# Precomputing the S5 rotation tables in phase 1 through a DRAM buffer, with re-paced table generators

A Trainium2 kernel in Tile, reviewed for correctness before it was run.

## The reference

~~~python
import math
import jax, jax.numpy as jnp
from jax import lax
import numpy as np
D_MODEL = 1024
BATCH = 1
SEQ = 2048
DEPTH = 1
D_MIX = D_MODEL
ATTN_WIDTH = D_MIX // 2
SSM_WIDTH = D_MIX - ATTN_WIDTH
QK_NOPE_DIM = 128
QK_ROPE_DIM = 64
V_HEAD_DIM = 128
N_ATTN_HEADS = ATTN_WIDTH // V_HEAD_DIM
Q_RANK = D_MODEL // 4
KV_RANK = D_MODEL // 8
ROPE_THETA = 10000.0
Q_BLOCK = 128
SSM_GROUP_CH = 16
SSM_GROUPS = SSM_WIDTH // SSM_GROUP_CH
SSM_STATE = 64
DT_MIN = 1e-3
DT_MAX = 1e-1
EPS = 1e-6
SPLITS = (Q_RANK, KV_RANK, QK_ROPE_DIM, ATTN_WIDTH, SSM_WIDTH, SSM_WIDTH)
D_IN = sum(SPLITS)
kernel_name = "hymba_mla_s5_sandwich_encoder"
def _rms_norm(x, g):
    xf = x.astype(jnp.float32)
    y = xf * lax.rsqrt(jnp.mean(xf * xf, axis=-1, keepdims=True) + EPS)
    return (y * g.astype(jnp.float32)).astype(x.dtype)
def _rope_tables(positions, dim):
    inv_freq = ROPE_THETA ** (-jnp.arange(0, dim, 2, dtype=jnp.float32) / dim)
    ang = positions.astype(jnp.float32)[..., None] * inv_freq
    return jnp.cos(ang), jnp.sin(ang)
def _apply_rope(t, cos, sin):
    tf = t.astype(jnp.float32)
    t1, t2 = jnp.split(tf, 2, axis=-1)
    return jnp.concatenate([t1 * cos - t2 * sin, t1 * sin + t2 * cos], axis=-1).astype(t.dtype)
def _mla_attention(z_q, z_kv, z_kr, positions, q_norm_g, w_uq, kv_norm_g, w_ukv):
    bsz, seq, _ = z_q.shape
    q = (_rms_norm(z_q, q_norm_g) @ w_uq).reshape(bsz, seq, N_ATTN_HEADS, QK_NOPE_DIM + QK_ROPE_DIM)
    q_nope, q_rope = q[..., :QK_NOPE_DIM], q[..., QK_NOPE_DIM:]
    kv = (_rms_norm(z_kv, kv_norm_g) @ w_ukv).reshape(bsz, seq, N_ATTN_HEADS, QK_NOPE_DIM + V_HEAD_DIM)
    k_nope, v = kv[..., :QK_NOPE_DIM], kv[..., QK_NOPE_DIM:]
    cos, sin = _rope_tables(positions, QK_ROPE_DIM)
    q_rope = _apply_rope(q_rope, cos[:, :, None, :], sin[:, :, None, :])
    k_rope = _apply_rope(z_kr, cos, sin)
    n_blocks = seq // Q_BLOCK
    scale = (QK_NOPE_DIM + QK_ROPE_DIM) ** -0.5
    def to_blocks(t):
        return t.reshape(bsz, n_blocks, Q_BLOCK, *t.shape[2:]).swapaxes(0, 1)
    def attend_block(args):
        qn, qr = args
        s = (jnp.einsum('bqhd,bkhd->bhqk', qn, k_nope, preferred_element_type=jnp.float32)
             + jnp.einsum('bqhr,bkr->bhqk', qr, k_rope, preferred_element_type=jnp.float32))
        p = jax.nn.softmax(s * scale, axis=-1).astype(v.dtype)
        return jnp.einsum('bhqk,bkhd->bqhd', p, v)
    o = lax.map(attend_block, (to_blocks(q_nope), to_blocks(q_rope)))
    return o.swapaxes(0, 1).reshape(bsz, seq, N_ATTN_HEADS * V_HEAD_DIM)
def _diag_scan_op(e_i, e_j):
    a_i, b_i = e_i
    a_j, b_j = e_j
    return a_j * a_i, a_j * b_i + b_j
def _s5_bidirectional(u, lam_re, lam_im, log_dt, b_re, b_im, c_re, c_im, d_skip):
    bsz, seq, _ = u.shape
    u_t = u.astype(jnp.float32).reshape(bsz, seq, SSM_GROUPS, SSM_GROUP_CH).transpose(1, 0, 2, 3)
    u_c = u_t.astype(jnp.complex64)
    y = jnp.zeros_like(u_t)
    for direction, reverse in ((0, False), (1, True)):
        lam = lax.complex(jnp.minimum(lam_re[direction].astype(jnp.float32), -1e-4),
                          lam_im[direction].astype(jnp.float32))
        dt = jnp.exp(log_dt[direction].astype(jnp.float32))[:, None]
        lam_bar = jnp.exp(lam * dt)
        b = lax.complex(b_re[direction].astype(jnp.float32), b_im[direction].astype(jnp.float32))
        b_bar = ((lam_bar - 1.0) / lam)[..., None] * b
        c = lax.complex(c_re[direction].astype(jnp.float32), c_im[direction].astype(jnp.float32))
        bu = jnp.einsum('sbgh,gph->sbgp', u_c, b_bar)
        a = jnp.broadcast_to(lam_bar, (seq, 1, SSM_GROUPS, SSM_STATE))
        _, h = lax.associative_scan(_diag_scan_op, (a, bu), reverse=reverse, axis=0)
        y = y + jnp.real(jnp.einsum('sbgp,ghp->sbgh', h, c))
    y = y + d_skip.astype(jnp.float32).reshape(SSM_GROUPS, SSM_GROUP_CH) * u_t
    return y.transpose(1, 0, 2, 3).reshape(bsz, seq, SSM_WIDTH).astype(u.dtype)
def setup_inputs(seed: int = 0) -> dict:
    key = jax.random.key(seed)
    ks = jax.random.split(key, 24)
    f32 = jnp.float32
    L, G, P, H = DEPTH, SSM_GROUPS, SSM_STATE, SSM_GROUP_CH
    def nrm(k, shape, std):
        return jax.random.normal(k, shape, f32) * std
    def gain(k, n):
        return 1.0 + 0.05 * jax.random.normal(k, (L, n), f32)
    x = jax.random.normal(ks[0], (BATCH, SEQ, D_MODEL), f32)
    inc = jax.random.randint(ks[1], (BATCH, SEQ), 1, 3, dtype=jnp.int32)
    positions = jnp.cumsum(inc, axis=1, dtype=jnp.int32) - 1
    n_idx = jnp.arange(P, dtype=f32)
    lam_re = -0.5 + 0.01 * jax.random.normal(ks[2], (L, 2, G, P), f32)
    lam_im = math.pi * n_idx + 0.01 * jax.random.normal(ks[3], (L, 2, G, P), f32)
    log_dt = jax.random.uniform(ks[4], (L, 2, G), f32, math.log(DT_MIN), math.log(DT_MAX))
    return {
        "x": x,
        "positions": positions,
        "pre_norm_g": gain(ks[5], D_MODEL),
        "w_in": nrm(ks[6], (L, D_MODEL, D_IN), D_MODEL ** -0.5),
        "q_norm_g": gain(ks[7], Q_RANK),
        "w_uq": nrm(ks[8], (L, Q_RANK, N_ATTN_HEADS * (QK_NOPE_DIM + QK_ROPE_DIM)), Q_RANK ** -0.5),
        "kv_norm_g": gain(ks[9], KV_RANK),
        "w_ukv": nrm(ks[10], (L, KV_RANK, N_ATTN_HEADS * (QK_NOPE_DIM + V_HEAD_DIM)), KV_RANK ** -0.5),
        "attn_out_g": gain(ks[11], ATTN_WIDTH),
        "s5_lam_re": lam_re,
        "s5_lam_im": lam_im,
        "s5_log_dt": log_dt,
        "s5_b_re": nrm(ks[12], (L, 2, G, P, H), (2.0 * H) ** -0.5),
        "s5_b_im": nrm(ks[13], (L, 2, G, P, H), (2.0 * H) ** -0.5),
        "s5_c_re": nrm(ks[14], (L, 2, G, H, P), (2.0 * P) ** -0.5),
        "s5_c_im": nrm(ks[15], (L, 2, G, H, P), (2.0 * P) ** -0.5),
        "s5_d": nrm(ks[16], (L, SSM_WIDTH), 1.0),
        "w_glu": nrm(ks[17], (L, SSM_WIDTH, SSM_WIDTH), SSM_WIDTH ** -0.5),
        "b_glu": nrm(ks[18], (L, SSM_WIDTH), 0.02),
        "ssm_out_g": gain(ks[19], SSM_WIDTH),
        "w_out": nrm(ks[20], (L, D_MIX, D_MODEL), D_MIX ** -0.5),
        "post_norm_g": gain(ks[21], D_MODEL),
    }
def reference(x, positions, pre_norm_g, w_in, q_norm_g, w_uq, kv_norm_g, w_ukv, attn_out_g,
              s5_lam_re, s5_lam_im, s5_log_dt, s5_b_re, s5_b_im, s5_c_re, s5_c_im, s5_d,
              w_glu, b_glu, ssm_out_g, w_out, post_norm_g):
    split_points = list(np.cumsum(SPLITS)[:-1])
    for l in range(DEPTH):
        h = _rms_norm(x, pre_norm_g[l])
        z = h @ w_in[l]
        z_q, z_kv, z_kr, g_attn, u_ssm, g_ssm = jnp.split(z, split_points, axis=-1)
        attn = _mla_attention(z_q, z_kv, z_kr, positions, q_norm_g[l], w_uq[l], kv_norm_g[l], w_ukv[l])
        attn = _rms_norm(attn, attn_out_g[l]) * jax.nn.silu(g_attn)
        ssm = _s5_bidirectional(u_ssm, s5_lam_re[l], s5_lam_im[l], s5_log_dt[l], s5_b_re[l], s5_b_im[l],
                                s5_c_re[l], s5_c_im[l], s5_d[l])
        ssm = jax.nn.gelu(ssm)
        ssm = ssm * jax.nn.sigmoid(ssm @ w_glu[l] + b_glu[l])
        ssm = _rms_norm(ssm, ssm_out_g[l]) * jax.nn.silu(g_ssm)
        mixed = jnp.concatenate([attn, ssm], axis=-1) @ w_out[l]
        x = x + _rms_norm(mixed, post_norm_g[l])
    return x
_drawn_inputs = setup_inputs
def setup_inputs(seed=0):
    import zlib
    import numpy as np
    out = dict(_drawn_inputs(seed))
    spreads = {}
    factors = {'s5_lam_re': 200.0,
     'b_glu': 8.0,
     'ssm_out_g': 9.221,
     'q_norm_g': 4.24,
     'attn_out_g': 4.163,
     's5_log_dt': 22.216,
     's5_b_re': 29.328,
     's5_b_im': 29.008,
     's5_c_re': 29.104,
     's5_c_im': 29.056,
     's5_lam_im': 8.0}
    for name, (base, spread) in spreads.items():
        noise = np.random.default_rng([zlib.crc32(name.encode()), seed]).standard_normal(out[name].shape)
        drawn = base * np.exp(spread * noise) if base else spread * noise
        out[name] = __import__('jax').numpy.asarray(drawn.astype(out[name].dtype))
    for name, factor in factors.items():
        out[name] = (out[name] * factor).astype(out[name].dtype)
    return out
~~~

## The kernel before

This version passed the check below.

Parts that the change does not touch are left out, as marked.

~~~python
import math
from contextlib import ExitStack
import numpy as np
import concourse.bass as bass
import concourse.tile as tile
from concourse import mybir
from concourse.masks import make_identity
from concourse._compat import with_exitstack
F32 = mybir.dt.float32
F32R = mybir.dt.float32r
BF16 = mybir.dt.bfloat16
I32 = mybir.dt.int32
AF = mybir.ActivationFunctionType
ALU = mybir.AluOpType
AX = mybir.AxisListType
PSUM = bass.MemoryType.PSUM
DRAM = bass.MemoryType.DRAM
P = 128
SEQ = 2048
DM = 1024
KD = DM // P
NT = SEQ // P
NH = 4
QR = 256
ROPE = 64
HALF = ROPE // 2
NZ = 448
NG = 32
GH = 16
T = 8
NC = SEQ // T
EPS = 1e-6
SCALE = (128 + 64) ** -0.5
MAGIC = 1.5 * 2.0 ** 23
TWO_PI = 2.0 * math.pi
# ... lines 36 to 40 left out
LN2_2 = float(np.float32(math.log(2.0) - LN2_1))
GELU_C = math.sqrt(2.0 / math.pi)
GELU_A = 0.044715
BUDGET = 1800
MANUAL = {mybir.EngineType.PE, mybir.EngineType.Activation, mybir.EngineType.DVE, mybir.EngineType.Pool, mybir.EngineType.SP}
def f32(a):
    return a.bitcast(F32)
class Metered:
    def __init__(self, eng):
        self.eng, self.n = eng, 0
    def __getattr__(self, name):
        f = getattr(self.eng, name)
        def call(out, *a, **k):
            self.n += 60 + math.prod(out.shape[1:])
            return f(out, *a, **k)
        return call
class Scratch:
    def __init__(self, pool, shape, tag):
        self.pool, self.shape, self.tag = pool, list(shape), tag
    def __call__(self):
        n = math.prod(self.shape[1:])
        t = self.pool.tile([P, 32 if n <= 32 else 512], F32, tag=self.tag, name=self.tag)[:, :n]
        return t.rearrange("p (a b) -> p a b", b=self.shape[2]) if len(self.shape) == 3 else t
def reduce_angle(eng, sc, out, ang):
    k = sc()
# ... lines 66 to 73 left out
def sincos(eng, sc, sin_out, cos_out, r):
# ... lines 75 to 81 left out
    yield
    s2 = sc()
    eng.scalar_tensor_tensor(s2, a, 1.0, r, ALU.add, ALU.mult)
    c = [(-1.0) ** n / math.factorial(2 * n) for n in range(1, 8)]
    eng.tensor_scalar(a, z, c[6], None, ALU.mult)
# ... lines 87 to 89 left out
    yield
    eng.scalar_tensor_tensor(sin_out, a, 1.0, s2, ALU.add, ALU.mult)
    yield
    eng.scalar_tensor_tensor(cos_out, s2, -0.5, s2, ALU.mult, ALU.mult)
    eng.tensor_scalar(cos_out, cos_out, 1.0, None, ALU.add)
    yield
def exp_of(eng, sc, pool, out, x):
# ... lines 97 to 108 left out
    e = pool.tile(sc.shape, I32, tag="expi", name="expi")
# ... lines 110 to 113 left out
def bc(ap, dims):
    return ap.to_broadcast(dims)
@with_exitstack
def tile_hymba(ctx, tc, x, pos, inv_freq, pre_g, w_in, q_g, w_uqT, w_uqr, kv_g, w_ukT, w_uv, attn_g,
# ... lines 118 to 121 left out
    V, A, G, PE, SP = nc.vector, nc.scalar, nc.gpsimd, nc.tensor, nc.sync
    xv = x.rearrange("(c s) d -> s c d", s=NT)
    ov = out.rearrange("(c s) d -> s c d", s=NT)
    dram = ctx.enter_context(tc.tile_pool(name="dram", bufs=1, space=DRAM))
    con = ctx.enter_context(tc.tile_pool(name="con", bufs=1))
    sm = ctx.enter_context(tc.tile_pool(name="sm", bufs=4))
    u_d = dram.tile([8, NG // 4, 2, 4 * GH, P], F32, tag="u_d", name="u_d")
    g_d = dram.tile([NT, P, 8, P], F32, tag="g_d", name="g_d")
    z_d = dram.tile([NT, P, NZ], F32, tag="z_d", name="z_d")
    o_d = dram.tile([NT, P, NH, P], F32, tag="o_d", name="o_d")
    y_d = dram.tile([8, NG // 4, 2, 4 * GH, P], F32, tag="y_d", name="y_d")
    k_d = dram.tile([NG, GH, 2 * T + 1, GH], F32, tag="k_d", name="k_d")
    ident = con.tile([P, P], F32, tag="ident", name="ident")
    make_identity(nc, ident)
    nhalf = con.tile([P, 4], F32, tag="nhalf", name="nhalf")
    G.memset(nhalf, -0.5)
    kvg = con.tile([P, 1], F32, tag="kvg", name="kvg")
    kvgs = con.tile([P, 1], F32, tag="kvgs", name="kvgs")
    qg = con.tile([P, 2], F32, tag="qg", name="qg")
    qgs = con.tile([P, 2], F32, tag="qgs", name="qgs")
    preg = con.tile([P, KD], F32, tag="preg", name="preg")
# ... lines 143 to 147 left out
    def rsqrt_of(ss, n, scale, eps=EPS):
        v = sm.tile([P, n], F32, tag=f"rv{n}", name="rv")
        r = sm.tile([P, n], F32, tag=f"rr{n}", name="rr")
        V.tensor_scalar(v, ss, scale, eps, ALU.mult, ALU.add)
        G.tensor_tensor(r, v, nhalf[:, :n], ALU.pow)
        return r
    def split(hi, lo, src, scale=None):
        if scale is None:
# ... lines 156 to 164 left out
    midp = ctx.enter_context(tc.tile_pool(name="mid", bufs=1, side="right"))
    ropec = midp.tile([P, NT, HALF], F32, tag="ropec", name="ropec")
    ropes = midp.tile([P, NT, 2, HALF], F32, tag="ropes", name="ropes")
    F, n_tab = {}, 0
    for nm, m in ([("qr", T), ("qi", T)] + [(f"bt{i}", GH) for i in range(3)] + [("br", GH), ("bi", GH)]
                  + [(f"ct{i}", GH) for i in range(3)] + [(f"aa{i}", 16) for i in range(4)]
                  + [("bc", 16), ("bs", 16), ("rt", 1)]):
        F[nm] = 4 * n_tab, m
        n_tab += m
    tab_d = dram.tile([P, NG // 4, 4 * n_tab], F32, tag="tab_d", name="tab_d")
    ph1, ph1a, ph1b, ph1g = (ExitStack() for _ in range(4))
    def pool(st, name, bufs, **kw):
        return st.enter_context(tc.tile_pool(name=name, bufs=bufs, reuse_waits="tile", **kw))
    wp = {"z": pool(ph1a, "wpa", 1)}
    wp["u"] = wp["z"]
    stg = pool(ph1, "stg", 8, side="right")
    jp = pool(ph1, "jp", 1, side="right")
    hp = pool(ph1, "hp", 1, side="right")
    hh = hp.tile([P, KD, 2, P], F32R, tag="hh", name="hh")
    hl = hp.tile([P, KD, 2, P], F32R, tag="hl", name="hl")
    wp["gs"] = pool(ph1, "wpc", 1, side="right")
    wp["ga"] = pool(ph1g, "wpb", 1, side="right")
    s5t = pool(ph1g, "s5t", 7, side="right")
    xp = pool(ph1b, "xp", 2, side="right")
    s5p = pool(ph1b, "s5p", 1, side="right")
    psT = pool(ph1, "psT", 2, space=PSUM)
    psZ = pool(ph1, "psZ", 5, space=PSUM)
    psK = pool(ph1, "psK", 1, space=PSUM)
    BLK = [("z", 0, NZ), ("u", 960, 512), ("ga", 448, 512), ("gs", 1472, 512)]
    wh, wl = {}, {}
    def load_raw(nm, c0, n, k):
        ring, tag = (stg, "st") if k % 4 == 3 else (s5t, "sc")
        raw = ring.tile([P, 512], F32, tag=tag, name=f"raw_{nm}{k}")
        SP.dma_start(raw[:, :n], w_in[k * P:(k + 1) * P, c0:c0 + n])
        return raw
    def split_w(nm, n, k, raw):
        if nm not in wh:
            wh[nm] = wp[nm].tile([P, KD, n], F32R, tag=f"wh_{nm}", name=f"wh_{nm}")
            wl[nm] = wp[nm].tile([P, KD, n], F32R, tag=f"wl_{nm}", name=f"wl_{nm}")
# ... lines 204 to 207 left out
    def load_x(s):
        xt = xp.tile([P, DM], F32, tag="xt", name=f"xt{s}")
        SP.dma_start(xt, xv[s])
        return xt
    def norm_x(xt):
        junk = jp.tile([P, DM], BF16, tag="junk", name="junk")
        ss = sm.tile([P, 1], F32, tag="ss", name="ss")
# ... lines 215 to 217 left out
    def turn(xt, t):
        pts = []
        for j in range(2):
            pt = psT.tile([P, 4, P], F32, tag="pt", name="pt")
            for k in range(4):
                PE.transpose(pt[:, k, :], xt[:, (4 * j + k) * P:(4 * j + k + 1) * P], ident)
            pts.append(pt)
        for j in range(2):
            split(hh[:, 4 * j:4 * j + 4, t, :], hl[:, 4 * j:4 * j + 4, t, :], pts[j])
    def gemm(nm, n, t, between=None):
        ps = psZ.tile([P, 512], F32, tag="z", name=f"z_{nm}")
        for k in range(KD):
            if k == 5 and between:
                between()
            mm3(ps[:, :n], hh[:, k, t, :], hl[:, k, t, :], wh[nm][:, k, :], wl[nm][:, k, :], k == 0, k == KD - 1)
        return ps
    def do_z(s, between=None):
        ps = gemm("z", NZ, s % 2, between)
        z = stg.tile([P, 512], F32, tag="st", name="zst")
        A.activation(z[:, :NZ], ps[:, :NZ], AF.Copy)
        junk = jp.tile([P, DM], BF16, tag="junk", name="junk")
        ss = sm.tile([P, 2], F32, tag="ss2", name="ss2")
        A.activation(junk[:, :256], z[:, 0:256], AF.Square, accum_out=ss[:, 0:1])
        A.activation(junk[:, 256:384], z[:, 256:384], AF.Square, accum_out=ss[:, 1:2])
        v = sm.tile([P, 2], F32, tag="rv2", name="rv")
        r = sm.tile([P, 2], F32, tag="rr2", name="rr")
# ... lines 244 to 249 left out
    def gemm_t(nm, half):
        ps = psZ.tile([P, 2, 2, P], F32, tag="z", name=f"z_{nm}")
        for j in range(2):
            w = slice((2 * half + j) * P, (2 * half + j + 1) * P)
            for k in range(KD):
                mm3(ps[:, j].rearrange("p t c -> p (t c)"), wh[nm][:, k, w], wl[nm][:, k, w],
                    hh[:, k].rearrange("p t c -> p (t c)"), hl[:, k].rearrange("p t c -> p (t c)"), k == 0, k == KD - 1)
        return ps
    def do_u(s, half):
        ps = gemm_t("u", half)
        st = stg.tile([P, 2, 2, P], F32, tag="st", name="ust")
# ... lines 261 to 265 left out
    def do_gate(s, nm, half, k):
        ps = gemm_t(nm, half)
        t = stg.tile([P, 2, 2, P], F32, tag="tt", name="tt", bufs=2)
        A.activation(t, ps, AF.Tanh, scale=0.5)
        st = stg.tile([P, 2, 2, P], F32, tag="st", name="gst")
# ... lines 271 to 273 left out
    VM = Metered(V)
    def rope_tables():
        pi = s5p.tile([P, NT], I32, tag="pi", name="pi")
        pf = s5p.tile([P, NT], F32, tag="pf", name="pf")
        SP.dma_start(pi, pos)
        V.tensor_copy(pf, pi)
        inv = s5p.tile([P, HALF], F32, tag="inv", name="inv")
# ... lines 281 to 283 left out
        d = [P, NT, HALF]
        VM.tensor_tensor(ang, bc(pf.unsqueeze(2), d), bc(inv.unsqueeze(1), d), ALU.mult)
        yield from reduce_angle(VM, sc, r, ang)
        yield from sincos(VM, sc, ropes[:, :, 1, :], ropec, r)
        VM.tensor_scalar(ropes[:, :, 0, :], ropes[:, :, 1, :], -1.0, None, ALU.mult)
    def s5_params():
        e = VM
        sc = Scratch(s5t, [P, NG], "scs")
        def new(tag, m=1):
            return s5p.tile([P, NG] + ([m] if m > 1 else []), F32, tag=tag, name=tag)
        def store(nm, ap):
            o, m = F[nm]
            G.dma_start(tab_d[:, :, o:o + 4 * m], ap.rearrange("p (q g) m -> p q (g m)", g=4))
        def neg(src, m):
            t_ = Scratch(s5t, [P, NG, m], "sc")()
            e.tensor_scalar(t_, src, -1.0, None, ALU.mult)
            return t_
        lr, li, ld = new("lr"), new("li"), new("ld")
        SP.dma_start(lr, lam_re)
        SP.dma_start(li, lam_im)
        for d in range(2):
            SP.dma_start(ld[64 * d:64 * d + 64, :], bc(log_dt[d:d + 1, :], [64, NG]))
        e.tensor_scalar(lr, lr, -1e-4, None, ALU.min)
        dt, a, b, r1, rT = new("dt"), new("pa"), new("pb"), new("r1"), new("rT")
        yield from exp_of(e, sc, s5t, dt, ld)
        yield
        e.tensor_tensor(a, lr, dt, ALU.mult)
        e.tensor_tensor(b, li, dt, ALU.mult)
        mag, cs, sn = new("mag"), new("cs"), new("sn")
        yield from exp_of(e, sc, s5t, mag, a)
        e.tensor_scalar(a, a, float(T), None, ALU.mult)
        yield from exp_of(e, sc, s5t, rT, a)
        store("rt", rT.unsqueeze(2))
        yield
        yield from reduce_angle(e, sc, r1, b)
        yield from sincos(e, sc, sn, cs, r1)
        yield
        lbr, lbi = new("lbr"), new("lbi")
# ... lines 322 to 347 left out
        while n < T:
            d = [P, NG, n]
            pr, pi_ = bc(wr[:, :, n:n + 1], d), bc(wi[:, :, n:n + 1], d)
            sr, si = wr[:, :, 1:n + 1], wi[:, :, 1:n + 1]
# ... lines 352 to 361 left out
            yield
        sg = Scratch(s5t, [P, NG, GH], "sc")
        for nm, w in (("qr", wr), ("qi", wi)):
            q = Scratch(s5t, [P, NG, T], "sc")()
            G.tensor_copy(q[0:64], w[0:64, :, 0:T])
            G.tensor_copy(q[64:P], w[64:P, :, 0:T][:, :, ::-1])
# ... lines 368 to 370 left out
        e.tensor_scalar(t, r1, float(T), None, ALU.mult)
        yield from reduce_angle(e, sc, phi, t)
        e.tensor_scalar(t, phi, 2.0, None, ALU.mult)
        yield from reduce_angle(e, sc, ph2, t)
        e.tensor_scalar(t, phi, 32.0, None, ALU.mult)
        yield from reduce_angle(e, sc, ph32, t)
        idx = {nm: s5p.tile([P, 16], F32, tag="idx" + nm, name="idx") for nm in "ab"}
        for nm, pat in (("b", [[1, 16]]), ("a", [[0, 2], [1, 8]])):
            G.iota(idx[nm], pat, base=0, channel_multiplier=0, allow_small_or_imprecise_dtypes=True)
        ep_r, ep_i = new("epr"), new("epi")
        d3 = [P, NG, 16]
        sp = Scratch(s5t, d3, "sc")
        for nm, src in (("b", ph2), ("a", ph32)):
# ... lines 384 to 387 left out
            ang, rr = sp(), sp()
            ix = bc(idx[nm].unsqueeze(1), d3)
            e.tensor_tensor(ang, bc(hi.unsqueeze(2), d3), ix, ALU.mult)
            yield from reduce_angle(e, sp, rr, ang)
            e.tensor_tensor(ang, bc(lo.unsqueeze(2), d3), ix, ALU.mult)
            yield
            e.tensor_tensor(rr, rr, ang, ALU.add)
            yield
            if nm == "a":
                e.tensor_tensor(rr[:, :, 8:16], rr[:, :, 8:16], bc(phi.unsqueeze(2), [P, NG, 8]), ALU.add)
                r0, rr = rr, sp()
                yield from reduce_angle(e, sp, rr, r0)
            so, co = sp(), sp()
            yield from sincos(e, sp, so, co, rr)
            if nm == "a":
                e.tensor_copy(ep_r, co[:, :, 8])
# ... lines 404 to 406 left out
            if nm == "b":
                store("bs", so)
                store("bc", co)
            else:
                store("aa3", so)
                store("aa2", co)
                store("aa1", neg(so, 16))
                store("aa0", neg(co, 16))
            yield
        br, bi = new("br", GH), new("bi", GH)
        d = [P, NG, GH]
        def cm(orr, oi, ar, ai, xr_, xi_):
            ar, ai = bc(ar.unsqueeze(2), d), bc(ai.unsqueeze(2), d)
            t1 = sg()
            e.tensor_tensor(orr, xr_, ar, ALU.mult)
# ... lines 422 to 434 left out
        SP.dma_start(rawi, b_im)
        yield from wait_steps(2)
        yield from cm(br, bi, fr, fi, rawr, rawi)
        store("br", br)
        store("bi", bi)
        yield
        x1, x2 = sg(), sg()
        yield from cm(x1, x2, ep_r, ep_i, br, bi)
        store("bt1", x1)
        store("bt2", x2)
# ... lines 445 to 448 left out
        store("bt0", neg(x2, GH))
        yield from wait_steps(2)
        pc = psK.tile([P, 4, P], F32, tag="k", name="pc")
        rawn = neg(rawi, GH)
        yield from wait_steps(1)
        for n in range(4):
            w = slice(8 * n, 8 * n + 8)
# ... lines 456 to 458 left out
        dsk = s5p.tile([P, 4], F32, tag="dsk", name="dsk")
        SP.dma_start(dsk, s5_d)
        yield from wait_steps(2)
        cst = Scratch(s5t, [P, 4, P], "sc")()
        for n in range(4):
# ... lines 464 to 468 left out
        x1, x2 = sg(), sg()
        yield from cm(x1, x2, lbr, lbi, rawr, rawi)
        store("ct0", x1)
        store("ct2", neg(x1, GH))
        store("ct1", neg(x2, GH))
        yield
    def tables():
        yield from rope_tables()
        yield from s5_params()
    gen = tables()
    def wait_steps(n):
        for _ in range(n):
            VM.n += BUDGET
            yield
    def step():
        VM.n -= BUDGET
        while VM.n < 0 and next(gen, "end") != "end":
            pass
    def blocks(s):
        pair = [(do_u, (s, 0)), (do_u, (s, 1)), (do_gate, (s, "ga", 0, 0)), (do_gate, (s, "ga", 1, 2)),
                (do_gate, (s, "gs", 0, 4)), (do_gate, (s, "gs", 1, 6))]
        x1 = xs[1]
# ... lines 491 to 494 left out
    def absorbed():
        uq = [s5t.tile([P, 512], F32, tag="sc", name=f"uqT{j}") for j in range(2)]
        ukT = s5t.tile([P, 512], F32, tag="sc", name="ukT")
# ... lines 498 to 502 left out
        for k in range(2):
            pw = psZ.tile([P, 512], F32, tag="z", name="pw")
            for h in range(NH):
                o = (h % 2) * 256 + k * P
                PE.matmul(pw[:, h * P:(h + 1) * P], uq[h // 2][:, o:o + P], ukT[:, h * P:(h + 1) * P], start=True, stop=True)
            pws.append(pw)
        yield
        raw = stg.tile([P, 2, 256], F32, tag="st", name="rawq")
# ... lines 511 to 516 left out
    xt = xp.tile([P, DM], F32, tag="xt", name="xt0")
# ... lines 518 to 523 left out
    ss = sm.tile([P, 2], F32, tag="ss2", name="ss")
    junk = jp.tile([P, DM], BF16, tag="junk", name="junk")
    for j, c in enumerate(halves):
        A.activation(junk[:, c], xt[:, c], AF.Square, accum_out=ss[:, j:j + 1])
    v, r = (sm.tile([P, 1], F32, tag=f"r{x_}1", name=f"r{x_}") for x_ in "vr")
# ... lines 529 to 540 left out
    for s in range(0, NT, 2):
        last = s + 2 == NT
        blk = blocks(s)
        for n in range(4 if last else 8):
            next(blk)
            if s == 0 and n == 0:
                load_w(*BLK[1])
                small_consts()
            if not last and n == 0:
                xs = [load_x(s + 2), load_x(s + 3)]
            if s == 0 and n in (1, 2):
                load_w(*BLK[1 + n])
            if not last and n in ((4, 5) if s == 0 else (1, 2)):
                norm_x(xs[n - (4 if s == 0 else 1)])
            if n == 7 and s == 0:
                turn(xs[0], 0)
            elif n >= 6 and s > 0:
                turn(xs[n - 6], n - 6)
            if s > 0:
                step()
    assert next(gen, "end") == "end"
    ph1b.close()
    ph1a.close()
    ph2, ph2s, ph2q, s5x = (ExitStack() for _ in range(4))
    vp = pool(ph2, "vp", 1)
    kn_h = vp.tile([P, NT, P], F32R, tag="kn_h", name="kn_h")
    kn_l = vp.tile([P, NT, P], F32R, tag="kn_l", name="kn_l")
    wuv = vp.tile([P, 512], F32, tag="wuv", name="wuv")
# ... lines 569 to 572 left out
    kT_h = kp.tile([P, SEQ], F32R, tag="kT_h", name="kT_h")
    kT_l = kp.tile([P, SEQ], F32R, tag="kT_l", name="kT_l")
    krS = kp.tile([P, SEQ], F32R, tag="krS", name="krS")
    def keys(q):
        t4 = slice(4 * q, 4 * q + 4)
        c = slice(q * 512, q * 512 + 512)
        zk = stg.tile([P, 4, P], F32, tag="st", name="zk")
        zr = stg.tile([P, 4, 2, HALF], F32, tag="st", name="zr")
# ... lines 581 to 583 left out
        kr2 = stg.tile([P, 4, 2, ROPE], F32, tag="st", name="kr2")
        kab = stg.tile([P, 2, 4, 2, HALF], F32, tag="tt", name="kab", bufs=2)
        V.tensor_tensor(kab[:, 0], zr, bc(ropec[:, t4, :].unsqueeze(2), [P, 4, 2, HALF]), ALU.mult)
        G.tensor_tensor(kab[:, 1], zr[:, :, ::-1, :], ropes[:, t4], ALU.mult)
        d2 = [P, 4, 2, ROPE]
        G.tensor_tensor(kr2, bc(kab[:, 0].rearrange("p s a b -> p s (a b)").unsqueeze(2), d2),
                        bc(kab[:, 1].rearrange("p s a b -> p s (a b)").unsqueeze(2), d2), ALU.add)
        A.activation(kn_h[:, t4, :], zk, AF.Copy)
        yield
        pt = psT.tile([P, 512], F32, tag="pt", name="ptk")
# ... lines 594 to 598 left out
        pr = psZ.tile([P, 512], F32, tag="z", name="ptr")
# ... lines 600 to 605 left out
    def load_zq(b):
        zqs[b] = qt_p.tile([P, 2, QR], F32, tag="zq", name="zq")
        SP.dma_start(zqs[b], z_d[2 * b:2 * b + 2, :, 0:QR].rearrange("s c d -> c s d"))
    def qprep(b, ps_pool, tg):
# ... lines 610 to 614 left out
        pt = ps_pool.tile([P, 512], F32, tag=tg, name="ptq")
# ... lines 616 to 620 left out
        zh = qt_p.tile([P, 2, 256], F32R, tag="zh", name="zh")
        zl = qt_p.tile([P, 2, 256], F32R, tag="zl", name="zl")
# ... lines 623 to 628 left out
        def nope(h):
            qo[h] = qp.tile([P, 4, 256], F32R, tag="qo", name=f"qo{b}_{h}")
            ps = ps_pool.tile([P, 512], F32, tag=tg, name="psq")[:, 0:256]
# ... lines 632 to 638 left out
        def rope(t):
            s = 2 * b + t
            ps = ps_pool.tile([P, 512], F32, tag=tg, name="psr")
# ... lines 642 to 647 left out
            ta = qt_p.tile(d, F32, tag="ta", name="ta")
            tb = qt_p.tile(d, F32, tag="tb", name="tb")
            V.tensor_tensor(ta, pv, bc(ropec[:, s, :].unsqueeze(1).unsqueeze(1), d), ALU.mult)
            V.tensor_tensor(tb, pv[:, :, ::-1, :], bc(ropes[:, s, :, :].unsqueeze(1), d), ALU.mult)
            q2 = qt_p.tile([P, NH, 2, ROPE], F32, tag="qd", name="qd", bufs=2)
            d2 = [P, NH, 2, ROPE]
            G.tensor_tensor(q2, bc(ta.rearrange("p h a b -> p h (a b)").unsqueeze(2), d2),
                            bc(tb.rearrange("p h a b -> p h (a b)").unsqueeze(2), d2), ALU.add)
            qd.append(q2)
            yield
        def rope_turn(t):
            pt = ps_pool.tile([P, NH, P], F32, tag=tg, name="ptr2")
# ... lines 660 to 668 left out
        for p_ in (rope(0), rope(1), nope(0), nope(1), nope(2), nope(3), rope_turn(0), rope_turn(1)):
            yield from p_
        return qo
    def both(*gens):
        out, live = [None] * len(gens), list(range(len(gens)))
        while live:
            for i in list(live):
                try:
                    next(gens[i])
                except StopIteration as e:
                    out[i] = e.value
# ... lines 680 to 700 left out
    wab_h = qt_p.tile([P, 2, 512], F32R, tag="wab_h", name="wab_h")
    wab_l = qt_p.tile([P, 2, 512], F32R, tag="wab_l", name="wab_l")
    wqr_h = qt_p.tile([P, 2, 256], F32R, tag="wqr_h", name="wqr_h")
    wqr_l = qt_p.tile([P, 2, 256], F32R, tag="wqr_l", name="wqr_l")
# ... lines 705 to 728 left out
    def q0run():
        qo0.append((yield from q0))
    both(q0run())
    ph1.close()
    s1 = pool(s5x, "s1", 1, side="right")
    s2 = pool(s5x, "s2", 1, side="right")
    psP = pool(ph2, "psP", 2, space=PSUM)
    psA = pool(ph2, "psA", 1, space=PSUM)
# ... lines 737 to 740 left out
    Gt = [s1.tile([P, 2 * NC + 2], F32, tag=f"G{i}", name=f"G{i}") for i in range(2)]
    Xm = [s1.tile([P, 2, NC], F32, tag=f"X{i}", name=f"X{i}") for i in range(2)]
    Bm = [s1.tile([P, 4, 2, 32], F32, tag=f"Bm{i}", name=f"Bm{i}") for i in range(2)]
# ... lines 744 to 746 left out
    def s5_load(q):
        tb = s1.tile([P, 4 * n_tab], F32, tag="tab", name=f"tab{q}", bufs=2)
        SP.dma_start(tb, tab_d[:, q, :])
        def fld(nm, n=1):
            o, m = F[nm]
            ap = tb[:, o:o + 4 * m * n]
            return ap.rearrange("p (r g m) -> p g r m", r=n, g=4) if n > 1 else ap.rearrange("p (g m) -> p g m", g=4)
        f = dict(qr=fld("qr"), qi=fld("qi"), bt=fld("bt0", 3), bb=fld("br", 2), ct=fld("ct0", 3), aa=fld("aa0", 4),
                 bc=fld("bc"), bs=fld("bs"), rt=fld("rt"), v=[])
        S5[q] = f
    def u_load(q):
        f = S5[q]
        f["u"] = s1.tile([P, 2, 4, P], F32, tag="u4", name=f"u4_{q}")
# ... lines 760 to 762 left out
    U = [s1.tile([P, 2, 4, P], F32R, tag=f"u{x_}", name=f"u{x_}") for x_ in "hl"]
    M = [s1.tile([P, 4, P], F32R, tag=f"m{x_}", name=f"m{x_}") for x_ in "hl"]
# ... lines 765 to 775 left out
    def ops4(tile_, q_r, q_i, c1, c2):
        d = [P, 2, T, GH]
        def q4(q):
            return bc(q.unsqueeze(1).unsqueeze(3), d)
        def c4(c):
            return bc(c.unsqueeze(2), d)
        return tile_.rearrange("p a (s h) -> p a s h", h=GH), q4(q_r), c4(c1), q4(q_i), c4(c2)
    def two(eng, tile_, tmp, *o):
        t4, q1, c1, q2, c2 = ops4(tile_, *o)
        eng.tensor_tensor(t4, q1, c1, ALU.mult)
        eng.tensor_tensor(ops4(tmp, *o)[0], q2, c2, ALU.mult)
    def v_build(q, i):
        f = S5[q]
        vt = s2.tile([P, 2, P], F32, tag="v", name="v", bufs=6)
        tmp = s2.tile([P, 2, P], F32, tag="tmp", name="tmp", bufs=2)
        two(G if q else V, vt, tmp, f["qr"][:, i, :], f["qi"][:, i, :], f["ct"][:, i, 0:2, :], f["ct"][:, i, 1:3, :])
        f["v"].append(vt)
        yield
        (G if q else V).tensor_tensor(vt, vt, tmp, ALU.add)
# ... lines 795 to 798 left out
    def k_build(q):
        f = S5[q]
        bm = Bm[q % 2]
        pk = psM.tile([P, 512], F32, tag="m", name="pk")
# ... lines 803 to 806 left out
        ks = s2.tile([P, P], F32, tag="ks", name="ks")
# ... lines 808 to 813 left out
        m3 = s1.tile([P, 4, P], F32, tag="m3", name="m3")
# ... lines 815 to 818 left out
    def in_time(t):
        return t.rearrange("p r (c a) -> p r a c", a=2)
    def of_tiles(t):
        return t.rearrange("p r (a c) -> p r a c", a=2)
    def group(g):
        q, i = divmod(g, 4)
        f = S5[q]
        uh, ul = (t_[:, :, i] for t_ in U)
        wt = s2.tile([P, 2, P], F32, tag="w", name="w")
        tmp = s2.tile([P, 2, P], F32, tag="tmp", name="tmp", bufs=2)
# ... lines 829 to 831 left out
        G.tensor_tensor(wt, wt, tmp, ALU.add)
        yield "pre"
        yield "post"
        t3 = s2.tile([P, 3, 16, 16], F32, tag="t3", name="t3", bufs=2)
        t3b = s2.tile([P, 2, 16, 16], F32, tag="t3b", name="t3b")
        d = [P, 2, 16, 16]
        def b4(t):
            return bc(t[:, i, :].unsqueeze(1).unsqueeze(1), d)
        G.tensor_tensor(t3[:, 0:2], bc(f["aa"][:, i, 1:3, :].unsqueeze(3), d), b4(f["bc"]), ALU.mult)
        G.tensor_tensor(t3b, bc(f["aa"][:, i, 0:2, :].unsqueeze(3), d), b4(f["bs"]), ALU.mult)
        yield "pre"
        yield "post"
        G.tensor_tensor(t3[:, 0:2], t3[:, 0:2], t3b, ALU.add)
        t3 = t3.rearrange("p a b c -> p a (b c)")
        yield "pre"
        pw = psM.tile([P, 512], F32, tag="m", name="pw2")
        for ri in range(2):
            PE.transpose(pw[:, ri * P:(ri + 1) * P], wt[:, ri, :], ident)
        wh_, wl_ = (s2.tile([P, 256], F32R, tag=x_, name=x_) for x_ in ("wTh", "wTl"))
        split(wh_, wl_, pw[:, 0:256])
        yield "post"
        A.activation(t3[:, 2, :], t3[:, 0, :], AF.Copy, scale=-1.0)
        yield "pre"
        yield "post"
        yield "pre"
        px = psM.tile([P, 2, NC], F32, tag="m", name="px")
        for ri in range(2):
            w = slice(ri * P, (ri + 1) * P)
            mm3(px[:, ri, :], wh_[:, w], wl_[:, w], uh, ul, True, True)
        yield "post"
        d = [P, 2, NC]
        co, si = bc(t3[:, 1:2, :], d), t3[:, ::-2, :]
        ta = s2.tile(d, F32, tag="ta", name="ta")
        tb = s2.tile(d, F32, tag="tb", name="tb")
        V.tensor_tensor(ta, px, co, ALU.mult)
        V.tensor_tensor(tb, px[:, ::-1, :], si, ALU.mult)
        yield "pre"
        yield "post"
        xm, gt = Xm[g % 2], Gt[g % 2]
        V.tensor_tensor(in_time(xm), of_tiles(ta), of_tiles(tb), ALU.add)
        yield "pre"
        yield "post"
# ... lines 874 to 882 left out
        hc = s2.tile(d, F32, tag="hc", name="hc")
        tb2 = s2.tile(d, F32, tag="tb2", name="tb2")
# ... lines 885 to 893 left out
        py = psY.tile([P, 2, P], F32, tag="y", name="py")
        mm3(py, M[0][:, i, :], M[1][:, i, :], uh, ul, True, False)
        yield "post"
        yield "pre"
# ... lines 898 to 901 left out
        if i == 0:
            f["y"] = s1.tile([P, 2, 4, P], F32, tag="y4", name=f"y4_{q}")
        A.activation(f["y"][:, :, i, :], py, AF.Copy)
        if i == 3:
            for s8 in range(8):
                SP.dma_start(y_d[s8, q].rearrange("a (g h) c -> h (a g) c", g=4),
                             f["y"][s8 * GH:(s8 + 1) * GH].rearrange("h a g c -> h (a g) c"))
        yield "end"
    S5_0 = 3
    START = [S5_0]
    for g_ in range(NG):
        START.append(START[-1] + (6 if g_ in (20, 21) else 7))
    PLACE = {t_: (g_, t_ - START[g_]) for g_ in range(NG) for t_ in range(START[g_], START[g_ + 1])}
    V_AT = [0, 1, 3, 4]
    live, extra = [], []
    def s5_pre(t):
        if t == -1:
            s5_load(0)
            u_load(0)
            extra.append(u_split(0, 0))
        if t in V_AT:
            extra.append(v_build(0, V_AT.index(t)))
        if t == 1:
            extra.append(b_build(0))
        if t == V_AT[3] + 2:
            extra.append(k_build(0))
        g, o = PLACE.get(t, (-1, 0))
        if g >= 0:
            q, i = divmod(g, 4)
            if o == 0:
                live.append(group(g))
                if i == 0 and q < 7:
                    s5_load(q + 1)
            if i == 1 and o == 3:
                extra.append(u_split(q, 1))
            if i == 1 and o == (4 if q == 0 else 0):
                extra.append(m_split(q))
            if q > 0 and i == 0 and o == 1:
                extra.append(k_build(q))
            if q < 7:
                if i == 1 and o == 5:
                    u_load(q + 1)
                if o == 5:
                    extra.append(v_build(q + 1, i))
                if i == 2 and o == 4:
                    extra.append(b_build(q + 1))
                if i == 3 and o == 4:
                    extra.append(u_split(q + 1, 0))
        for x_ in list(extra):
            if next(x_, "end") == "end":
                extra.remove(x_)
        for x_ in live:
            next(x_)
    def s5_post(t):
        for x_ in list(live):
            if next(x_) == "end":
                live.remove(x_)
    def scores(qo, st, i):
# ... lines 960 to 962 left out
        ps = psS.tile([P, 512], F32, tag="s", name="sc")
# ... lines 964 to 970 left out
    def expo(st, i):
        qt, kb = i % 2, i // 2
        e = ep.tile([P, 512], F32, tag="e", name="e")
        A.activation(e, st.pop("s"), AF.Exp, bias=st["nm"][:, qt, kb:kb + 1], accum_out=st["L"][:, qt, kb:kb + 1])
        st["e"][qt, kb] = e
    def stats(st):
        nm, L = st["nm"], st["L"]
        d = [P, 2, 4]
        m = sm.tile([P, 2], F32, tag="m", name="m")
        V.tensor_reduce(m, nm, AX.X, ALU.min)
        f = sm.tile(d, F32, tag="f", name="f")
# ... lines 982 to 986 left out
        t = sm.tile([P, 2], F32, tag="lt", name="lt")
# ... lines 988 to 1000 left out
    def transp(st, j, tail=None):
        pt = (psX if tail and j % 3 == 2 else psP).tile([P, 2, 2, P], F32, tag="p", name="pt2")
# ... lines 1003 to 1007 left out
        if tail is None:
            hi = pp.tile([P, 512], F32R, tag="phi", name="phi")
            lo = pp.tile([P, 512], F32R, tag="plo", name="plo")
        else:
            hi = pp.tile([P, 512], F32R, tag="phi" if j % 2 else "plo", name="phi")
            lo = ep.tile([P, 512], F32R, tag="e", name="plo")
# ... lines 1014 to 1017 left out
    def av(st, j):
        if j == 0:
            st["av"] = psA.tile([P, 256], F32, tag="av", name="av")
# ... lines 1021 to 1028 left out
        if j == 7:
            st["avs"] = op.tile([P, 256], F32, tag="avs", name="avs", bufs=1)
            A.activation(st["avs"], st["av"], AF.Copy)
    def unit_out(b, h, st):
        ps = psQ.tile([P, 512], F32, tag="q", name="po")[:, 0:256]
        PE.matmul(ps, wuv[:, h * P:(h + 1) * P], st["avs"], start=True, stop=True)
        o = op.tile([P, 2, P], F32, tag="o", name="o")
# ... lines 1036 to 1039 left out
    def out_weights():
# ... lines 1041 to 1043 left out
        def load_w3(n):
            raws.append(rawp.tile([P, DM], F32, tag="raw", name="raw"))
# ... lines 1046 to 1052 left out
        ga = wp3.tile([P, KD], F32, tag="ga", name="ga")
        SP.dma_start(ga[:, 0:4], attn_g)
        SP.dma_start(ga[:, 4:8], ssm_g)
        halfc = wp3.tile([P, 1], F32, tag="halfc", name="halfc")
        G.memset(halfc, 0.5)
        hb = wp3.tile([P, 4], F32, tag="hb", name="hb")
        SP.dma_start(hb, b_glu)
        ones = wp3.tile([P, 1], F32, tag="ones", name="ones")
        G.memset(ones, 1.0)
        wg_h = wp3.tile([P, 4, 512], F32R, tag="wg_h", name="wg_h")
        wg_l = wp3.tile([P, 4, 512], F32R, tag="wg_l", name="wg_l")
        W3.update(hb=hb, ones=ones, wg_h=wg_h, wg_l=wg_l)
        for k in range(KD):
            wo_h[k] = wp3.tile([P, DM], F32R, tag=f"woh{k}", name=f"woh{k}")
            wo_l[k] = wp3.tile([P, DM], F32R, tag=f"wol{k}", name=f"wol{k}")
# ... lines 1068 to 1086 left out
    def mixer():
# ... lines 1088 to 1095 left out
        def load_y(m):
            a, s8 = divmod(2 * m, 8)
            y = yp.tile([P, 4, 2, P], F32, tag="y", name="y")
# ... lines 1099 to 1102 left out
        def load_og(d):
            pl, m = og[d["m"] % 2], d["m"]
            d["o"] = pl.tile([P, 4, 2, P], F32, tag="o", name="o")
            d["g"] = pl.tile([P, 8, 2, P], F32, tag="g", name="g")
# ... lines 1107 to 1109 left out
        def gelu(d):
            ys = [half(d["y"], h) for h in range(2)]
            ts = [tp.tile([P, 512], F32, tag="t", name="t") for h in range(2)]
# ... lines 1113 to 1125 left out
            for nm in ("yh", "yl"):
                d[nm] = tp.tile([P, 4, 2, P], F32R, tag=nm, name=nm, bufs=2 if nm == "yh" else 1)
# ... lines 1128 to 1136 left out
        def glu(d, ob):
            j = ob % 2
            if j == 0:
                d["pg"].append(ps3.tile([P, 2, 2 * P], F32, tag="pg", name="pg"))
# ... lines 1141 to 1144 left out
        def part(d, src, h, c):
            if "ah" not in d:
                for nm in ("ah", "al"):
                    d[nm] = lp["a", d["m"] % 2].tile([P, 8, 2, P], F32R, tag=nm, name=nm)
# ... lines 1149 to 1153 left out
        def squares(d, src, h, scale):
            q = tp.tile([P, 2, 2 * P], F32, tag="sq", name="sq")
            A.activation(q.rearrange("p a c -> p (a c)"), half(src, h), AF.Square, scale=scale)
            return q
        def summed(d, sq):
            acc = tp.tile([P, 2 * P], F32, tag="acc", name="acc")
# ... lines 1160 to 1178 left out
        def ssm(d):
            ys, gs = ([half(d["y"], h) for h in range(2)], [half(d["g"], 2 + h) for h in range(2)])
            vs = [tp.tile([P, 2, 2 * P], F32, tag="v", name="v") for h in range(2)]
# ... lines 1182 to 1205 left out
        def factors(d):
            ss = ps3.tile([P, 4], F32, tag="ss", name="ss", bufs=1)
# ... lines 1208 to 1212 left out
        PARTS, LAST = [(0, 512), (512, DM)], [(0, 512), (512, 768), (768, DM)]
        def wout_mm(d, t, cs):
            c = slice(*cs)
            d["po"] = []
            for br in range(2):
                po = lp["ps"].tile([P, 512], F32, tag="o", name="po")[:, 0:c.stop - c.start]
# ... lines 1219 to 1221 left out
        def comb(d, t, cs):
            if cs[0] == 0:
                d["res"][t] = (lp["res"].tile([P, DM], F32, tag="res", name="res"),
                               sm.tile([P, 4], F32, tag="ss2", name="ss2"), [])
            res, s2_, sums = d["res"][t]
            c, w = slice(*cs), slice(0, cs[1] - cs[0])
            u = lp["u"].tile([P, 512], F32, tag="u", name="u")[:, w]
# ... lines 1229 to 1231 left out
            jk = lp["u"].tile([P, 512], BF16, tag="jk", name="jk", bufs=1)[:, w]
# ... lines 1233 to 1238 left out
        def post(d, t):
            res, _, sums = d["res"].pop(t)
            s = 2 * d["m"] + t
            r = sm.tile([P, 1], F32, tag="rr1", name="rr")
# ... lines 1243 to 1252 left out
        def load_x3(d, t):
            d["x", t] = lp["xr"].tile([P, DM], F32, tag="xr", name="xr")
# ... lines 1255 to 1258 left out
        NP = NT // 2
# ... lines 1260 to 1289 left out
        postg = pool(ctx, "pg", 1).tile([P, DM], F32, tag="postg", name="postg")
# ... lines 1291 to 1351 left out
    NU = len(units)
# ... lines 1353 to 1355 left out
    NLAG, LAG, AVLAG = 9, 11, 2
    QOFF = {0, 1, 2, 4, 5, 6}
    s5_pre(-1)
    p3 = None
    TAIL = [[(0, "V"), (1, "A"), (2, "G"), (3, "G")], [(k, "G") for k in range(4, 8)]]
    for t in range(8 * NU + LAG + AVLAG + 2):
# ... lines 1362 to 1367 left out
        if n < NU:
            b, h = units[n]
            if i == 0:
                sts[n] = dict(e={}, p={}, nm=sm.tile([P, 2, 4], F32, tag="nm", name="nm"),
                              L=sm.tile([P, 2, 4], F32, tag="L", name="L"))
# ... lines 1373 to 1428 left out
_OUTS = [((SEQ, DM), "float32")]
# ... lines 1430 to 1461 left out
def build(nc, arrays):
    args = [nc.dram_tensor(f"in_{k}_dram", a.shape, mybir.dt.from_np(a.dtype), kind="ExternalInput").ap()
            for k, a in arrays.items()]
    outs = [nc.dram_tensor(f"out_{i}_dram", shape, mybir.dt.from_np(np.dtype(dtype)), kind="ExternalOutput").ap()
# ... lines 1466 to 1477 left out
~~~

## The change

Each S5 group used to build its 256-entry rotation table `t3` on GpSimd inside the attention phase. The change builds all 32 tables earlier, while phase 1 is dominated by the input projection, and stores them in `ph_d`, so that `group` needs only one DMA. A second generator, `phasors`, advances once per `step()` as soon as the `aa` and `bc`/`bs` tables are stored, and twice once the main generator is done. The S5 parameters now run before the rope tables, and `BUDGET` rises so that both generators end within phase 1.

~~~diff
--- before.py
+++ after.py
@@ -40,9 +40,9 @@
 LN2_1 = float(np.float32(0.693359375))
 LN2_2 = float(np.float32(math.log(2.0) - LN2_1))
 GELU_C = math.sqrt(2.0 / math.pi)
 GELU_A = 0.044715
-BUDGET = 1800
+BUDGET = 2300
 MANUAL = {mybir.EngineType.PE, mybir.EngineType.Activation, mybir.EngineType.DVE, mybir.EngineType.Pool, mybir.EngineType.SP}
 def f32(a):
     return a.bitcast(F32)
 class Metered:
@@ -171,8 +171,9 @@
                   + [("bc", 16), ("bs", 16), ("rt", 1)]):
         F[nm] = 4 * n_tab, m
         n_tab += m
     tab_d = dram.tile([P, NG // 4, 4 * n_tab], F32, tag="tab_d", name="tab_d")
+    ph_d = dram.tile([NG, P, 2, 256], F32, tag="ph_d", name="ph_d")
     ph1, ph1a, ph1b, ph1g = (ExitStack() for _ in range(4))
     def pool(st, name, bufs, **kw):
         return st.enter_context(tc.tile_pool(name=name, bufs=bufs, reuse_waits="tile", **kw))
     wp = {"z": pool(ph1a, "wpa", 1)}
@@ -186,8 +187,9 @@
     wp["ga"] = pool(ph1g, "wpb", 1, side="right")
     s5t = pool(ph1g, "s5t", 7, side="right")
     xp = pool(ph1b, "xp", 2, side="right")
     s5p = pool(ph1b, "s5p", 1, side="right")
+    php = pool(ph1b, "php", 1, side="right")
     psT = pool(ph1, "psT", 2, space=PSUM)
     psZ = pool(ph1, "psZ", 5, space=PSUM)
     psK = pool(ph1, "psK", 1, space=PSUM)
     BLK = [("z", 0, NZ), ("u", 960, 512), ("ga", 448, 512), ("gs", 1472, 512)]
@@ -411,8 +413,9 @@
                 store("aa3", so)
                 store("aa2", co)
                 store("aa1", neg(so, 16))
                 store("aa0", neg(co, 16))
+                made.append(True)
             yield
         br, bi = new("br", GH), new("bi", GH)
         d = [P, NG, GH]
         def cm(orr, oi, ar, ai, xr_, xi_):
@@ -472,19 +475,44 @@
         store("ct2", neg(x1, GH))
         store("ct1", neg(x2, GH))
         yield
     def tables():
+        yield from s5_params()
         yield from rope_tables()
-        yield from s5_params()
-    gen = tables()
+    made = []
+    def phasors():
+        d = [P, 2, 16, 16]
+        for q in range(NG // 4):
+            tb = php.tile([P, 5, 4, 16], F32, tag="pht", name="pht")
+            o = F["aa0"][0]
+            SP.dma_start(tb[:, 0:3].rearrange("p r g m -> p (r g m)"), tab_d[:, q, o:o + 192])
+            o = F["bc"][0]
+            SP.dma_start(tb[:, 3:5].rearrange("p r g m -> p (r g m)"), tab_d[:, q, o:o + 128])
+            yield
+            for i in range(4):
+                t2 = php.tile(d, F32, tag="ph", name="ph")
+                t2b = psK.tile(d, F32, tag="k", name="phb")
+                def b4(r):
+                    return bc(tb[:, r, i, :].unsqueeze(1).unsqueeze(1), d)
+                G.tensor_tensor(t2, bc(tb[:, 1:3, i, :].unsqueeze(3), d), b4(3), ALU.mult)
+                V.tensor_tensor(t2b, bc(tb[:, 0:2, i, :].unsqueeze(3), d), b4(4), ALU.mult)
+                V.tensor_tensor(t2, t2, t2b, ALU.add)
+                SP.dma_start(ph_d[4 * q + i], t2.rearrange("p r a c -> p r (a c)"))
+                if i < 3:
+                    yield
+    gen, phs = tables(), phasors()
     def wait_steps(n):
         for _ in range(n):
             VM.n += BUDGET
             yield
     def step():
         VM.n -= BUDGET
         while VM.n < 0 and next(gen, "end") != "end":
             pass
+        if made:
+            next(phs, None)
+        if VM.n < 0:
+            next(phs, None)
     def blocks(s):
         pair = [(do_u, (s, 0)), (do_u, (s, 1)), (do_gate, (s, "ga", 0, 0)), (do_gate, (s, "ga", 1, 2)),
                 (do_gate, (s, "gs", 0, 4)), (do_gate, (s, "gs", 1, 6))]
         x1 = xs[1]
@@ -557,9 +585,9 @@
             elif n >= 6 and s > 0:
                 turn(xs[n - 6], n - 6)
             if s > 0:
                 step()
-    assert next(gen, "end") == "end"
+    assert next(gen, "end") == "end" and next(phs, "end") == "end"
     ph1b.close()
     ph1a.close()
     ph2, ph2s, ph2q, s5x = (ExitStack() for _ in range(4))
     vp = pool(ph2, "vp", 1)
@@ -831,19 +859,12 @@
         yield "post"
         G.tensor_tensor(wt, wt, tmp, ALU.add)
         yield "pre"
         yield "post"
-        t3 = s2.tile([P, 3, 16, 16], F32, tag="t3", name="t3", bufs=2)
-        t3b = s2.tile([P, 2, 16, 16], F32, tag="t3b", name="t3b")
-        d = [P, 2, 16, 16]
-        def b4(t):
-            return bc(t[:, i, :].unsqueeze(1).unsqueeze(1), d)
-        G.tensor_tensor(t3[:, 0:2], bc(f["aa"][:, i, 1:3, :].unsqueeze(3), d), b4(f["bc"]), ALU.mult)
-        G.tensor_tensor(t3b, bc(f["aa"][:, i, 0:2, :].unsqueeze(3), d), b4(f["bs"]), ALU.mult)
+        t3 = s2.tile([P, 3, 256], F32, tag="t3", name="t3", bufs=2)
+        SP.dma_start(t3[:, 0:2, :], ph_d[g])
         yield "pre"
         yield "post"
-        G.tensor_tensor(t3[:, 0:2], t3[:, 0:2], t3b, ALU.add)
-        t3 = t3.rearrange("p a b c -> p a (b c)")
         yield "pre"
         pw = psM.tile([P, 512], F32, tag="m", name="pw2")
         for ri in range(2):
             PE.transpose(pw[:, ri * P:(ri + 1) * P], wt[:, ri, :], ident)
~~~

## The check

The check is the build for the chip, then a run in the instruction-level simulator with its race detector on. The run must end, and the outputs must be finite and agree with the reference within bounds. The ways it can end:

A. it passes
B. a data race: two accesses to the same memory (SBUF, PSUM or DRAM) that nothing orders, a PSUM bank conflict among them
C. a semaphore race: a wait that different increments can meet, or an increment or clear that is not ordered with a wait and can change what the wait sees
D. deadlock or hang: instructions wait on each other for ever, whether the build finds the cycle, the simulator stops, or the run times out
E. NaN or inf turns up in an output or on the way
F. wrong values: finite, but they differ from the reference by more than the check allows
G. a read of memory that was never written or still holds another tile's data, or an access out of bounds
H. the build refuses the kernel: no space, an operand or instruction that the hardware rules do not allow, or a check of the builder such as low-precision accumulation
I. the chip stops the program with an error

## The review, before the run

**Table contents: safe.** `F` places `aa0..aa2` side by side at 64 floats each, so `o:o + 192` fills `tb[:, 0:3]`. `bc` and `bs` follow each other, so `o:o + 128` fills `tb[:, 3:5]`. The product `tb[:, 1:3]`·bc + `tb[:, 0:2]`·bs is the old formula, with the same operand order and fp32 throughout.

**DRAM ordering: safe.** `made.append(True)` runs after `store("aa0", ...)`, and the "b" pass has already stored `bs` and `bc`. Every read of `tab_d` is therefore traced after its writes. `ph_d` is a pool tile, so Tile orders its phase-1 stores before the `SP.dma_start(t3[:, 0:2, :], ph_d[g])` loads.

**`group`: safe.** `t3` keeps two buffers. A takes `t3[:, 2, :]` from `t3[:, 0, :]` later, and `t3[:, ::-2, :]` is unchanged.

**Operand rules: safe.** V writes fp32 to PSUM, then reads one PSUM input and one SBUF input. GpSimd touches only SBUF.

**Step count: likely safe.** There are 6·8 + 4 = 52 steps. `phasors` needs 32 resumes before the assert, which can supply the 33rd. By estimate `made` falls near step 20 to 23. The old budget passed, so the main generator ends by about step 42. That gives about 39 or more resumes.

**SBUF: tight.** `php` adds 1280 + 2048 bytes per partition. The visible phase-1 pools without `s5p` come to roughly 199 KB of about 213 KB. Putting `t2b` in PSUM suggests that the space was counted, but the hidden lines prevent proof.

**PSUM slot `psK`, tag "k": the place that deserves the least trust.** `psT` 2 + `psZ` 5 + `psK` 1 already take all eight banks, so "k" has exactly one slot. It now has two interleaved users:

- `pc = psK.tile([P, 4, P], F32, tag="k", name="pc")` in `s5_params`.
- `t2b = psK.tile(d, F32, tag="k", name="phb")` in `phasors`.

`pc` stays live across yields. It appears to be filled in the `for n in range(4)` loop, with its writers in the hidden lines. Then comes `yield from wait_steps(2)`, and only afterwards the `cst` loop that should consume it. Each wait adds `BUDGET` and yields, which ends that `step()`. The step then runs `if made: next(phs, None)`. So at least two resumes of `phasors` fall between the fill of `pc` and its last read.

`phasors` cannot be finished by then. Between `made` and `pc` lie the waits 2 + 2 + 1 and two `cm` calls plus negations, about 8000 metered units or 3.5 steps. That is about 9 resumes of the 33. Every resume after the first writes a `phb`.

The trace order is therefore:

1. PE fills `pc`.
2. V writes `phb`, which needs the "k" slot.
3. V adds and SP stores.
4. The same happens again for the next `phb`.
5. The `cst` code reads `pc`, most likely on V through `e`.

The slot frees only after step 5, yet V must pass step 2 first. Before the change `pc` was the only visible user of `psK`, so this could not arise.

The cycle could be avoided if the scheduler moved the `cst` reads ahead of the blocked `phb` write. Nothing they need depends on `phb`. However, `MANUAL` names all five engines, and the code paces its work by hand with `wait_steps` and budgets. Both indicate that each engine keeps program order. If `cst` reads on another engine, V still stalls with two steps of V work queued behind it.

The remedy would be a separate slot for `phb`, or holding `phasors` back while `pc` is live.

A: 0.26, B: 0.02, C: 0.01, D: 0.58, E: 0.01, F: 0.02, G: 0.02, H: 0.07, I: 0.01

Forecast: D.

## The result

The version deadlocked.

~~~text
DeadlockException: Deadlock detected!
Tile phb_2959 (needed by I-2961, InstTensorTensor from kernel.py::497) is waiting for a slot of tag 'k' of pool 'psK' (bufs=1); all of that tag's slots are held by pc_2867.
If the tiles on a line above must be live at the same time, raise bufs= for their tag or give some of them another tag.
  line 1495, in kernel: build(nc, arrays)
  line 1488, in build: with tile.TileContext(nc) as tc:
~~~

## The repair

A later version passed the same check. Against the failing version:

~~~diff
--- before.py
+++ after.py
@@ -445,46 +445,48 @@
         yield from cm(x1, x2, ep_r, ep_i, br, bi)
         store("bt1", x1)
         store("bt2", x2)
         rawr, rawi = sg(), sg()
         SP.dma_start(rawr, c_re)
         SP.dma_start(rawi, c_im)
         yield
         store("bt0", neg(x2, GH))
         yield from wait_steps(2)
+        held.append(True)
         pc = psK.tile([P, 4, P], F32, tag="k", name="pc")
         rawn = neg(rawi, GH)
         yield from wait_steps(1)
         for n in range(4):
             w = slice(8 * n, 8 * n + 8)
             for j, (l_, r_) in enumerate(((br, rawr), (bi, rawn))):
                 PE.matmul(pc[:, n, :], l_[:, w, :].rearrange("p g h -> p (g h)"),
                           r_[:, w, :].rearrange("p g h -> p (g h)"), start=j == 0, stop=j == 1)
         dsk = s5p.tile([P, 4], F32, tag="dsk", name="dsk")
         SP.dma_start(dsk, s5_d)
         yield from wait_steps(2)
         cst = Scratch(s5t, [P, 4, P], "sc")()
         for n in range(4):
             e.scalar_tensor_tensor(cst[:, n, :], ident, dsk[:, n:n + 1], pc[:, n, :], ALU.mult, ALU.add)
+        held.clear()
         for j in range(8):
             w = slice(GH * j, GH * j + GH)
             SP.dma_start(k_d[j::8, :, T, :].rearrange("n i h -> i n h"), cst[w, :, w])
         yield
         x1, x2 = sg(), sg()
         yield from cm(x1, x2, lbr, lbi, rawr, rawi)
         store("ct0", x1)
         store("ct2", neg(x1, GH))
         store("ct1", neg(x2, GH))
         yield
     def tables():
         yield from s5_params()
         yield from rope_tables()
-    made = []
+    made, held = [], []
     def phasors():
         d = [P, 2, 16, 16]
         for q in range(NG // 4):
             tb = php.tile([P, 5, 4, 16], F32, tag="pht", name="pht")
             o = F["aa0"][0]
             SP.dma_start(tb[:, 0:3].rearrange("p r g m -> p (r g m)"), tab_d[:, q, o:o + 192])
             o = F["bc"][0]
             SP.dma_start(tb[:, 3:5].rearrange("p r g m -> p (r g m)"), tab_d[:, q, o:o + 128])
             yield
@@ -502,21 +504,19 @@
     gen, phs = tables(), phasors()
     def wait_steps(n):
         for _ in range(n):
             VM.n += BUDGET
             yield
     def step():
         VM.n -= BUDGET
         while VM.n < 0 and next(gen, "end") != "end":
             pass
-        if made:
-            next(phs, None)
-        if VM.n < 0:
+        for _ in range((bool(made) + (VM.n < 0)) * (not held)):
             next(phs, None)
     def blocks(s):
         pair = [(do_u, (s, 0)), (do_u, (s, 1)), (do_gate, (s, "ga", 0, 0)), (do_gate, (s, "ga", 1, 2)),
                 (do_gate, (s, "gs", 0, 4)), (do_gate, (s, "gs", 1, 6))]
         x1 = xs[1]
         z0, z1 = [(do_z, (s, (lambda: turn(x1, 1)) if s <= 2 else None))], [(do_z, (s + 1,))]
         for f, a in z0 + z1 + pair if s in (0, NT - 2) else z0 + pair + z1:
             f(*a)
             yield
~~~

## Which parts matter

Each of these was run through the same check:

- only the part of the repair at lines 481 to 481 (from `made = []`) of the failing version: deadlocked, as before
- the repair without its part at lines 454 to 454 (from `pc = psK.tile([P, 4, P], F32, tag="k", name="pc")`) of the failing version: deadlocked, as before
- the repair without its part at lines 468 to 468 (from `for j in range(8):`) of the failing version: was refused by the build ("AssertionError:  /   line 1494, in kernel: build(nc, arrays) /   line 1488, in build: tile_hymba(tc, *args, *outs)")
- the repair without its part at lines 511 to 513 (from `if made:`) of the failing version: deadlocked, as before

## Why

**The slot.** Pool `psK` has one buffer, and the change gives tag "k" a second user. `s5_params` has `pc = psK.tile([P, 4, P], F32, tag="k", name="pc")`. The new `phasors` has `t2b = psK.tile(d, F32, tag="k", name="phb")`.

**Lifetime of pc.** The repair prints the lines around it. `PE.matmul(pc[:, n, :], ...)` fills all four quarters in one resume. Then comes `yield from wait_steps(2)`. Only afterwards does `e.scalar_tensor_tensor(cst[:, n, :], ident, dsk[:, n:n + 1], pc[:, n, :], ALU.mult, ALU.add)` read it. Here `e` is `VM`, so that read runs on V.

**What falls in between.** Each wait adds `BUDGET` and yields. `step()` subtracts `BUDGET` once and leaves its loop when `VM.n` is no longer negative, so each wait ends its step. The step then runs `if made: next(phs, None)`. `made` is already set, because it is appended before `pc` is made. Two waits therefore give two resumes of `phasors` between the fill and the read. Every resume after the first writes one `phb`, by `V.tensor_tensor(t2b, ...)`.

**Code order and cycle.** The holder, `pc`, is first written earlier. The waiter, the V write of `phb`, comes next. The V reads of `pc` come last. `phb` cannot have the slot until those reads are done, and they stand behind the waiting write in V's code order. The message agrees: `phb_2959` waits, `pc_2867` holds the only slot, and I-2961 is an `InstTensorTensor`. Counting from `made = []` at line 481, line 497 is the `t2b` multiply.

The wait between `psK.tile` and the first matmul also lets at least one `phb` in. A slot is given at the first write, so a `phb` there is written before `pc` and needs nothing from it.

**The repair.** `held.append(True)` precedes `pc`, `held.clear()` follows its last read, and `step()` multiplies its count of resumes by `(not held)`. No `phb` is then traced while `pc` is live. This cures the fault: the two tiles never needed to be live together, and `bufs=1` stays.

The runs decide the parts:

- Without `held.append(True)`, nothing sets the gate, and the build deadlocks as before.
- Without the new loop in `step()`, nothing reads the gate, and the build deadlocks as before.
- Without `held.clear()`, `phasors` stays paused for good and the build is refused with an `AssertionError`. That fits the assert that ends with `next(phs, "end") == "end"`, although the trace does not name that line.
- `made, held = [], []` alone only declares the list, and the build deadlocks as before.

`BUDGET`, `ph_d`, the new order in `tables()` and the DMA in `group` stay unchanged in the version that passed. The resumes lost to the pause, at least three, still leave enough to finish.

**Not settled.** No run shows why the scheduler did not move the `cst` reads ahead of the blocked write. The use of `MANUAL` is not shown. A separate slot for `t2b`, or setting `held` only just before the matmuls, was not run. `psT` 2, `psZ` 5 and `psK` 1 already fill the eight banks, so raising `bufs` alone leaves no bank for it.

## On a chip

The build stops, so no program from this version reaches a chip. If the same order were issued with the slot guarded by a wait, VectorE would hang, because its queue is strict FIFO by the Trainium skill's "PSUM — Partial Sum Buffer" page and the reads that free the bank stand behind the waiting write. Without that wait, the code shows that `phb` would overwrite `pc` before `cst` reads it; neither case was run.

## The review in hindsight

The review forecast D and named the tag, the holder and the waiter that the tool printed. The deciding step was to follow control flow across the two generators: "So at least two resumes of `phasors` fall between the fill of `pc` and its last read." With the arithmetic of `step()` the number is exactly two.

It also checked that `phasors` could not be finished by then, which closes the obvious escape. That estimate rested partly on lines left out, and the tool's message confirmed it.

Its guess that the `cst` code reads `pc` "most likely on V through `e`" is borne out by the lines printed in the repair. Its "likely safe" on the step count is supported too, since the repaired version passes although the pause takes away at least three resumes.

One place went unexamined. `pc` is created before `wait_steps(1)` and first written after it, so a `phb` falls there as well. That does no harm, and the review, which counted from the fill, was right to leave it out, though it did not say why.

The remaining doubt, that the scheduler might move the reads ahead, was argued from `MANUAL` and from the hand pacing with `wait_steps` and budgets. The shown lines did not settle it.

## What to carry to other kernels

When a change puts a second tile on a tag with one buffer, list every yield between the first write and the last read of the older tile, and see what other code runs there. A generator resumed from the same pacing function can place its write inside that span although the source text keeps the two far apart. If the older tile's reads come after the newer tile's write on the same engine, suspect a deadlock. Pausing the second user over the span cured it here without another bank, but the pause must also be lifted: without `held.clear()` the build was refused with an `AssertionError`.
